# A change to a kernel

A Trainium2 kernel in Tile. Each change is traced through the code before it is run; then its result is given, and at the end why.

## The inputs

From the reference program:

~~~python
D_MODEL = 1024
BATCH = 1
SEQ = 256
DEPTH = 2
D_MIX = D_MODEL
D_RG = D_MIX // 2
RG_BLOCKS = 8
RG_BLOCK_W = D_RG // RG_BLOCKS
CONV_W = 4
RG_C = 8.0
GLA_HEADS = 4
GLA_VD = D_MIX - D_RG
GLA_KD = GLA_VD // 2
GLA_DK = GLA_KD // GLA_HEADS
GLA_DV = GLA_VD // GLA_HEADS
GLA_RANK = 16
GLA_TAU = 16.0
GLA_CHUNK = 64
D_IN = 2 * D_RG + 2 * GLA_KD + 2 * GLA_VD + GLA_RANK
D_FF = 2816
N_EXPERTS = 8
TOP_K = 2
N_DENSE = (DEPTH + 1) // 2
N_MOE = DEPTH // 2
EPS = 1e-6
kernel_name = "hybrid_rglru_gla_moe_adaln_trunk"
_drawn_inputs = setup_inputs
def setup_inputs(seed: int = 0) -> dict:
    key = jax.random.key(seed)
    ks = jax.random.split(key, 32)
    def nrm(k, shape, scale):
        return scale * jax.random.normal(k, shape, jnp.float32)
    a0 = jax.random.uniform(ks[13], (DEPTH, D_RG), jnp.float32, 0.9, 0.999)
    a_root = a0 ** (1.0 / RG_C)
    rg_lambda = jnp.log(a_root) - jnp.log1p(-a_root)
    return {
        "x": nrm(ks[0], (BATCH, SEQ, D_MODEL), 1.0),
        "c": nrm(ks[1], (BATCH, D_MODEL), 1.0),
        "ada_w": nrm(ks[2], (DEPTH, D_MODEL, 6 * D_MODEL), 0.5 * D_MODEL ** -0.5),
        "ada_b": nrm(ks[3], (DEPTH, 6 * D_MODEL), 0.01),
        "norm_mix_g": 1.0 + nrm(ks[4], (DEPTH, D_MODEL), 0.05),
        "norm_ffn_g": 1.0 + nrm(ks[5], (DEPTH, D_MODEL), 0.05),
        "w_in": nrm(ks[6], (DEPTH, D_MODEL, D_IN), D_MODEL ** -0.5),
        "rg_conv_w": nrm(ks[7], (DEPTH, CONV_W, D_RG), CONV_W ** -0.5),
        "rg_conv_b": nrm(ks[8], (DEPTH, D_RG), 0.01),
        "rg_wa": nrm(ks[9], (DEPTH, RG_BLOCKS, RG_BLOCK_W, RG_BLOCK_W), RG_BLOCK_W ** -0.5),
        "rg_ba": nrm(ks[10], (DEPTH, D_RG), 0.01),
        "rg_wx": nrm(ks[11], (DEPTH, RG_BLOCKS, RG_BLOCK_W, RG_BLOCK_W), RG_BLOCK_W ** -0.5),
        "rg_bx": nrm(ks[12], (DEPTH, D_RG), 0.01),
        "rg_lambda": rg_lambda,
        "gla_wg2": nrm(ks[14], (DEPTH, GLA_RANK, GLA_KD), GLA_RANK ** -0.5),
        "gla_bg": nrm(ks[15], (DEPTH, GLA_KD), 0.1),
        "gla_norm_g": 1.0 + nrm(ks[16], (DEPTH, GLA_DV), 0.05),
        "w_out": nrm(ks[17], (DEPTH, D_MIX, D_MODEL), D_MIX ** -0.5),
        "ffn_w1": nrm(ks[18], (N_DENSE, D_MODEL, D_FF), D_MODEL ** -0.5),
        "ffn_w3": nrm(ks[19], (N_DENSE, D_MODEL, D_FF), D_MODEL ** -0.5),
        "ffn_w2": nrm(ks[20], (N_DENSE, D_FF, D_MODEL), D_FF ** -0.5),
        "router_w": nrm(ks[21], (N_MOE, D_MODEL, N_EXPERTS), D_MODEL ** -0.5),
        "moe_w1": nrm(ks[22], (N_MOE, N_EXPERTS, D_MODEL, D_FF), D_MODEL ** -0.5),
        "moe_w3": nrm(ks[23], (N_MOE, N_EXPERTS, D_MODEL, D_FF), D_MODEL ** -0.5),
        "moe_w2": nrm(ks[24], (N_MOE, N_EXPERTS, D_FF, D_MODEL), D_FF ** -0.5),
        "final_g": 1.0 + nrm(ks[25], (D_MODEL,), 0.05),
    }
def setup_inputs(seed=0):
    import zlib
    import numpy as np
    out = dict(_drawn_inputs(seed))
    spreads = {}
    factors = {'rg_conv_b': 4.403, 'rg_ba': 64.0, 'rg_bx': 44.518, 'gla_bg': 3.915, 'gla_norm_g': 3.926}
    for name, (base, spread) in spreads.items():
        noise = np.random.default_rng([zlib.crc32(name.encode()), seed]).standard_normal(out[name].shape)
        drawn = base * np.exp(spread * noise) if base else spread * noise
        out[name] = __import__('jax').numpy.asarray(drawn.astype(out[name].dtype))
    for name, factor in factors.items():
        out[name] = (out[name] * factor).astype(out[name].dtype)
    return out
~~~

## The kernel

This version passes the check below. Parts that the changes do not touch are left out, as marked.

~~~python
from contextlib import ExitStack
import concourse.bass as bass
import concourse.tile as tile
from concourse import mybir
from concourse._compat import with_exitstack
from concourse.masks import make_identity
F32 = mybir.dt.float32
F32R = mybir.dt.float32r
I32 = mybir.dt.int32
AF = mybir.ActivationFunctionType
ALU = mybir.AluOpType
AX = mybir.AxisListType
PSUM = bass.MemoryType.PSUM
P = 128
SEQ, D, DEPTH = 256, 1024, 2
NT = SEQ // P
KD = D // P
DFF = 2816
KF = DFF // P
NE = 8
EPS = 1e-6
TAU = 16.0
RAW_BUFS = 6
SPLIT_BUFS = 5
_COLS = {}
def _plan_cols():
    off = 0
    for name, n in (
        ("nmg", 16), ("nfg", 16), ("cT", 8), ("convw", 32), ("convb", 8), ("ba", 8),
        ("bx", 8), ("lam", 8), ("bg", 4), ("glag", 2), ("rw", 64),
    ):
        _COLS[name] = (off, n)
        off += n
    return off
NCOLS = _plan_cols()
# ... lines 36 to 57 left out
):
    nc = tc.nc
    pe, dve, act, pool = nc.tensor, nc.vector, nc.scalar, nc.gpsimd
    cst = ctx.enter_context(tc.tile_pool(name="cst", bufs=1))
    wk = ctx.enter_context(tc.tile_pool(name="wk", bufs=2))
    rawp = ctx.enter_context(tc.tile_pool(name="rawp", bufs=RAW_BUFS))
    splp = ctx.enter_context(tc.tile_pool(name="splp", bufs=SPLIT_BUFS))
    psa = ctx.enter_context(tc.tile_pool(name="psa", bufs=4, space=PSUM))
    psb = ctx.enter_context(tc.tile_pool(name="psb", bufs=2, space=PSUM))
    psm = ctx.enter_context(tc.tile_pool(name="psm", bufs=2, space=PSUM))
    uid = [0]
    def nm(s):
        uid[0] += 1
        return f"{s}{uid[0]}"
    def pa():
        return psa.tile([P, 512], F32, tag="a", name=nm("pa"))
    def pb():
        return psb.tile([P, 512], F32, tag="b", name=nm("pb"))
    def pm():
        return psm.tile([P, 512], F32, tag="m", name=nm("pm"))
    def const(shape, dt, name):
        return cst.tile(shape, dt, tag=name, name=name)
    def load(ap):
        t = rawp.tile([P, 2048], F32, tag="raw", name=nm("raw"))
        nc.sync.dma_start(t[:], ap)
        return t
    def split(src, n=1024):
        hi = splp.tile([P, 1024], F32R, tag="whi", name=nm("whi"))
        lo = splp.tile([P, 1024], F32R, tag="wlo", name=nm("wlo"))
        act.activation(hi[:, :n], src, AF.Copy)
        dve.tensor_tensor(lo[:, :n], src, hi[:, :n].bitcast(F32), op=ALU.subtract)
        return hi, lo
    def mm3(ps, l_hi, l_lo, r_hi, r_lo, first, last):
        pe.matmul(ps, l_hi, r_hi, start=first, stop=False)
        pe.matmul(ps, l_hi, r_lo, start=False, stop=False)
        pe.matmul(ps, l_lo, r_hi, start=False, stop=last)
# ... lines 94 to 97 left out
    def col(name, i, n=1):
        o = _COLS[name][0] + i
        return cv[:, o:o + n]
    ident = const([P, P], F32, "ident")
# ... lines 102 to 108 left out
    cs = const([P, KD], F32, "cs")
    act.activation(cs[:], col("cT", 0, 8), AF.Silu)
    cact = const([P, KD, 32], F32, "cact")
    dve.tensor_copy(cact[:], cs[:].unsqueeze(2).to_broadcast([P, KD, 32]))
    lam = col("lam", 0, 8)
    spc = const([P, 8], F32, "spc")
    nspc = const([P, 8], F32, "nspc")
    e_ = const([P, 8], F32, "sp_e")
    s_ = const([P, 8], F32, "sp_s")
    q_ = const([P, 8], F32, "sp_q")
    act.activation(e_[:], lam, AF.Abs)
    act.activation(e_[:], e_[:], AF.Exp, scale=-1.0)
    dve.tensor_scalar(s_[:], e_[:], 2.0, None, op0=ALU.add)
    dve.reciprocal(s_[:], s_[:])
    dve.tensor_tensor(s_[:], s_[:], e_[:], op=ALU.mult)
    dve.tensor_tensor(q_[:], s_[:], s_[:], op=ALU.mult)
    dve.memset(e_[:], 1.0 / 19.0)
    for k in range(8, -1, -1):
        dve.tensor_tensor(e_[:], e_[:], q_[:], op=ALU.mult)
        dve.tensor_scalar(e_[:], e_[:], 1.0 / (2 * k + 1), None, op0=ALU.add)
    dve.tensor_tensor(e_[:], e_[:], s_[:], op=ALU.mult)
    dve.tensor_scalar(s_[:], lam, -1.0, 0.0, op0=ALU.mult, op1=ALU.max)
    dve.scalar_tensor_tensor(s_[:], e_[:], 2.0, s_[:], op0=ALU.mult, op1=ALU.add)
    dve.tensor_scalar(spc[:], s_[:], 8.0, None, op0=ALU.mult)
    dve.tensor_scalar(nspc[:], s_[:], -8.0, None, op0=ALU.mult)
    keep = const([P, SEQ], F32, "keep")
    pool.memset(keep[:], 1.0)
    pool.memset(keep[:].rearrange("p (c i) -> p c i", i=64)[:, :, 0:1], 0.0)
    cmf = const([P, P], F32, "cmf")
    pool.memset(cmf[:], 1.0)
    pool.affine_select(cmf[:], cmf[:], pattern=[[1, P]], compare_op=ALU.is_ge, fill=0.0,
                       base=0, channel_multiplier=-1)
    pool.memset(cmf[0:64, 64:128], 0.0)
    cmask = const([P, P], I32, "cmask")
    dve.tensor_copy(cmask[:], cmf[:])
    def transpose(o, i):
        pe.transpose(o, i, ident[:i.shape[0], :i.shape[0]])
    gate_m = const([P, D], F32, "gate_m")
    gate_f = const([P, D], F32, "gate_f")
    mod = {}
    def ada_group(layer, g):
        bias = wk.tile([P, 512], F32, tag="abias", name=nm("abias"))
        for j in range(4):
            o = g * 2048 + j * 512
            act.dma_start(bias[32 * j:32 * j + 32, :],
                          ada_b[layer:layer + 1, o:o + 512].to_broadcast([32, 512]))
        ps = pb()
        for k in range(KD):
            w = load(ada_w[layer, k * P:(k + 1) * P, g * 2048:(g + 1) * 2048])
            for j in range(4):
                pe.matmul(ps[32 * j:32 * j + 32, :], cact[:, k, :], w[:, j * 512:(j + 1) * 512],
                          start=(k == 0), stop=(k == KD - 1))
        row = wk.tile([P, 512], F32, tag="arow", name=nm("arow"))
        dve.tensor_tensor(row[:], ps[:], bias[:], op=ALU.add)
        kinds = (("sh_m", "sc_m"), ("gt_m", "sh_f"), ("sc_f", "gt_f"))[g]
        if any(kd[:2] != "gt" for kd in kinds):
            tp = pm()
            tv = tp[:].rearrange("p (b j) -> p b j", b=4)
            for b in range(4):
                transpose(tv[:, b, :], row[:, b * P:(b + 1) * P])
            for v, kd in enumerate(kinds):
                if kd[:2] == "gt":
                    continue
                m = cst.tile([P, KD], F32, tag=f"{kd}{layer}", name=f"{kd}{layer}")
                for jj in range(2):
                    c0 = 32 * (2 * v + jj)
                    dve.tensor_copy(m[:, 4 * jj:4 * jj + 4].unsqueeze(2), tv[:, :, c0:c0 + 1])
                if kd[:2] == "sc":
                    gn = col("nmg" if kd == "sc_m" else "nfg", 8 * layer, 8)
                    dve.scalar_tensor_tensor(m[:], m[:], 1.0, gn, op0=ALU.add, op1=ALU.mult)
                mod[kd, layer] = m
        for v, kd in enumerate(kinds):
            if kd[:2] != "gt":
                continue
            dst = gate_m if kd == "gt_m" else gate_f
            for jj in range(2):
                c0 = 32 * (2 * v + jj)
                bp = pm()
                pe.matmul(bp[:], ident[:, c0:c0 + 1].to_broadcast([P, P]), row[:], start=True, stop=True)
                act.activation(dst[:, jj * 512:(jj + 1) * 512], bp[:], AF.Copy)
    def rms(dst):
        ss = wk.tile([P, NT], F32, tag="ss", name=nm("ss"))
        for b in range(NT):
            act.activation(dst[:, b, :], xs[:, b, :], AF.Square, accum_out=ss[:, b:b + 1])
        dve.tensor_scalar(ss[:], ss[:], 1.0 / D, EPS, op0=ALU.mult, op1=ALU.add)
        rs = wk.tile([P, NT], F32, tag="rs", name=nm("rs"))
        pool.tensor_tensor(rs[:], ss[:], mhalf[:, :NT], op=ALU.pow)
        for b in range(NT):
            dve.tensor_scalar(dst[:, b, :], xs[:, b, :], rs[:, b:b + 1], None, op0=ALU.mult)
    def modulated(xn, a, b, use):
        for k in range(0, KD, 2):
            tp = pm()
            tv = tp[:].rearrange("p (k t) -> p k t", k=2)
            for kk in range(2):
                for t in range(NT):
                    transpose(tv[:, kk, t * P:(t + 1) * P], xn[:, t, (k + kk) * P:(k + kk + 1) * P])
            h = wk.tile([P, 2, SEQ], F32, tag="h32", name=nm("h32"))
            for kk in range(2):
                act.activation(h[:, kk, :], tv[:, kk, :], AF.Identity,
                               bias=b[:, k + kk:k + kk + 1], scale=a[:, k + kk:k + kk + 1])
            use(k, h)
    def hi_lo_into(hi, lo):
        def use(k, h):
            dve.tensor_copy(hi[:, k:k + 2, :], h[:])
            dve.tensor_tensor(lo[:, k:k + 2, :], h[:], hi[:, k:k + 2, :].bitcast(F32), op=ALU.subtract)
        return use
    def wide(tag):
        return cst.tile([P, KD, SEQ], F32R, tag=tag, name=nm(tag))
    def stationary_pair(ps, unit, h_hi, h_lo):
        parts = [split(unit[:, 0:1024]), split(unit[:, 1024:2048])]
        pv = ps.rearrange("p (b t) -> p b t", b=2)
        for b in range(2):
            for k in range(KD):
                hi, lo = parts[k // 4]
                o = (k % 4) * 256 + b * P
                wh, wl = hi[:, o:o + P], lo[:, o:o + P]
                pe.matmul(pv[:, b, :], wh, h_hi[:, k, :], start=(k == 0), stop=False)
                pe.matmul(pv[:, b, :], wh, h_lo[:, k, :], start=False, stop=False)
                pe.matmul(pv[:, b, :], wl, h_hi[:, k, :], start=False, stop=(k == KD - 1))
        return pv
    def residual(units, kt, l_hi, l_lo, gate):
        acc = [[pb(), pb()], [pa(), pa()]]
        n = 2 * len(units)
        for u, ap in enumerate(units):
            w = load(ap)
            for i in range(2):
                k = kt(2 * u + i)
                hi, lo = split(w[:, i * 1024:(i + 1) * 1024])
                for t in range(NT):
                    for c in range(2):
                        mm3(acc[t][c][:], l_hi[:, k, t * P:(t + 1) * P], l_lo[:, k, t * P:(t + 1) * P],
                            hi[:, c * 512:(c + 1) * 512], lo[:, c * 512:(c + 1) * 512],
                            2 * u + i == 0, 2 * u + i == n - 1)
        for t in range(NT):
            for c in range(2):
                s = slice(c * 512, (c + 1) * 512)
                y = wk.tile([P, 512], F32, tag="y", name=nm("y"))
                dve.tensor_tensor(y[:], acc[t][c][:], gate[:, s], op=ALU.mult)
                dve.tensor_tensor(xs[:, t, s], xs[:, t, s], y[:], op=ALU.add)
    def mixer(layer, before_out):
        xn = cst.tile([P, NT, D], F32, tag="xn", name=nm("xn"))
        rms(xn)
        h_hi, h_lo = wide("wide_hi"), wide("wide_lo")
        modulated(xn, mod["sc_m", layer], mod["sh_m", layer], hi_lo_into(h_hi, h_lo))
        with tc.tile_pool(name=f"mix{layer}", bufs=1) as mp:
            def mt(shape, name, dt=F32):
                return mp.tile(shape, dt, tag=name, name=f"{name}{layer}")
            bda, bdx = mt([P, 4, P], "bda"), mt([P, 4, P], "bdx")
            for bd, w in ((bda, wa), (bdx, wx)):
                pool.memset(bd[:], 0.0)
                for p in range(2):
                    act.dma_start(bd[64 * p:64 * p + 64, :, 64 * p:64 * p + 64],
                                  w[layer, p::2].rearrange("g d e -> d g e"))
            wg = mt([16, 256], "wg")
            act.dma_start(wg[:], wg2[layer])
            fw = mt([P, P], "fw")
            act.dma_start(fw[:], winf[layer])
            fhi, flo = mt([P, P], "fhi", F32R), mt([P, P], "flo", F32R)
            act.activation(fhi[:], fw[:], AF.Copy)
            dve.tensor_tensor(flo[:], fw[:], fhi[:].bitcast(F32), op=ALU.subtract)
            ps = pa()
# ... lines 270 to 279 left out
            for b in range(2):
                bgc = col("bg", 2 * layer + b)
                act.activation(ya[:, b, :], pv[:, b, :], AF.Abs, bias=bgc)
                dve.tensor_scalar(lf[:, b, :], pv[:, b, :], bgc, 0.0, op0=ALU.add, op1=ALU.min)
            act.activation(ya[:], ya[:], AF.Exp, scale=-1.0)
            act.activation(ya[:], ya[:], AF.Ln, bias=one[:])
            dve.tensor_tensor(lf[:], lf[:], ya[:], op=ALU.subtract)
            for b in range(2):
                dve.tensor_tensor_scan(cum[:, b, :], keep[:], lf[:, b, :], 0.0, op0=ALU.mult, op1=ALU.add)
            def chunks(t):
                return t[:].rearrange("p b (c i) -> p (b c) i", i=64)
            e1, e2, e3, e4 = (mt([P, 2, SEQ], f"e{i}") for i in range(4))
            cc = chunks(cum)
            dve.tensor_tensor(chunks(ya), cc, cc[:, :, 31:32].to_broadcast([P, 8, 64]), op=ALU.subtract)
            dve.tensor_tensor(chunks(lf), cc, cc[:, :, 63:64].to_broadcast([P, 8, 64]), op=ALU.subtract)
            act.activation(e1[:], ya[:], AF.Exp, scale=1.0 / TAU)
            act.activation(e2[:], ya[:], AF.Exp, scale=-1.0 / TAU)
            act.activation(e3[:], lf[:], AF.Exp, scale=-1.0 / TAU)
            act.activation(e4[:], cum[:], AF.Exp, scale=1.0 / TAU)
            dec = mt([P, 8], "dec")
            dve.tensor_copy(dec[:].unsqueeze(2), chunks(e4)[:, :, 63:64])
            ps = pa()
            pv = stationary_pair(ps[:], load(win[layer, 0]), h_hi, h_lo)
            dve.tensor_tensor(e2[:], e2[:], pv, op=ALU.mult)
            dve.tensor_tensor(e3[:], e3[:], pv, op=ALU.mult)
            kloc, kend = e2, e3
            ps = pa()
            pv = stationary_pair(ps[:], load(win[layer, 1]), h_hi, h_lo)
            dve.scalar_tensor_tensor(e1[:], e1[:], 0.125, pv, op0=ALU.mult, op1=ALU.mult)
            dve.scalar_tensor_tensor(e4[:], e4[:], 0.125, pv, op0=ALU.mult, op1=ALU.mult)
            qloc, qint = e1, e4
            tp = pm()
            tv = tp[:].rearrange("p (t b c) -> p t b c", t=2, b=2)
            for t in range(NT):
                for b in range(2):
                    transpose(tv[:, t, b, :], kend[:, b, t * P:(t + 1) * P])
            kn = mt([P, 2, 2, P], "ya")
            act.activation(kn[:], tv, AF.Copy)
            st = mt([P, 2, 4, P], "st")
            pool.memset(st[:], 0.0)
            sc = [pm(), pm()]
            for b in range(2):
                for t in range(NT):
                    for h in range(2):
                        r = slice(64 * h, 64 * h + 64)
                        pe.matmul(sc[h][:].rearrange("p (n i) -> p n i", n=4)[:, 2 * b + t, :],
                                  kloc[r, b, t * P:(t + 1) * P], qloc[r, b, t * P:(t + 1) * P],
                                  start=True, stop=True)
            for h in range(2):
                dve.copy_predicated(st[:, h], cmask[:].unsqueeze(1).to_broadcast([P, 4, P]),
                                    sc[h][:].rearrange("p (n i) -> p n i", n=4))
            xp = mt([P, 4, SEQ + 4], "xp")
            pool.memset(xp[:, :, 0:3], 0.0)
            u = mt([P, 4, SEQ], "u")
            for i in range(2):
                ps = pa()
                pv = stationary_pair(ps[:], load(win[layer, 2 + i]), h_hi, h_lo)
                act.activation(xp[:, 2 * i:2 * i + 2, 3:3 + SEQ], pv, AF.Copy)
                for g in (2 * i, 2 * i + 1):
                    cw = lambda tap: col("convw", 16 * layer + 4 * tap + g)
                    dve.tensor_scalar(u[:, g, :], xp[:, g, 0:SEQ], cw(0), col("convb", 4 * layer + g),
                                      op0=ALU.mult, op1=ALU.add)
                    for tap in range(1, 4):
                        dve.scalar_tensor_tensor(u[:, g, :], xp[:, g, tap:tap + SEQ], cw(tap), u[:, g, :],
                                                 op0=ALU.mult, op1=ALU.add)
            r_, i_ = mt([P, 4, SEQ], "r_"), mt([P, 4, SEQ], "i_")
            for dst, bd, bn in ((r_, bda, "ba"), (i_, bdx, "bx")):
                for i in range(2):
                    ps = pa()
                    pv = ps[:].rearrange("p (b t) -> p b t", b=2)
                    for b in range(2):
                        g = 2 * i + b
                        pe.matmul(pv[:, b, :], bd[:, g, :], u[:, g, :], start=True, stop=True)
                    for b in range(2):
                        g = 2 * i + b
                        act.activation(dst[:, g, :], pv[:, b, :], AF.Sigmoid, bias=col(bn, 4 * layer + g))
            th = mt([P, 4, SEQ + 4], "xp")[:, :, :SEQ]
            for g in range(4):
                act.activation(th[:, g, :], r_[:, g, :], AF.Tanh, scale=spc[:, 4 * layer + g:4 * layer + g + 1])
            for g in range(4):
                act.activation(r_[:, g, :], r_[:, g, :], AF.Exp, scale=nspc[:, 4 * layer + g:4 * layer + g + 1])
            dve.tensor_tensor(u[:], u[:], i_[:], op=ALU.mult)
            act.activation(i_[:], r_[:], AF.Square)
            dve.scalar_tensor_tensor(th, i_[:], 1.0, th, op0=ALU.add, op1=ALU.mult)
            act.activation(th, th, AF.Sqrt)
            dve.memset(th[:, :, 0:1], 1.0)
            dve.tensor_tensor(u[:], u[:], th, op=ALU.mult)
            for g in range(4):
                dve.tensor_tensor_scan(i_[:, g, :], r_[:, g, :], u[:, g, :], 0.0, op0=ALU.mult, op1=ALU.add)
            def natural(u0, dst, func):
                ps = [pa(), pa()]
                for i in range(2):
                    w = load(win[layer, u0 + i])
                    for j in range(2):
                        hi, lo = split(w[:, j * 1024:(j + 1) * 1024])
                        for kk in range(2):
                            k = 4 * i + 2 * j + kk
                            s = slice(kk * 512, (kk + 1) * 512)
                            for t in range(NT):
                                ts_ = slice(t * P, (t + 1) * P)
                                mm3(ps[t][:], h_hi[:, k, ts_], h_lo[:, k, ts_], hi[:, s], lo[:, s],
                                    k == 0, k == KD - 1)
                for t in range(NT):
                    act.activation(dst[:, t, :], ps[t][:], func)
            vg = cst.tile([P, NT, D], F32, tag="xn", name=nm("vg"))
            v, gl = vg[:, :, 0:512], vg[:, :, 512:1024]
            natural(4, v, AF.Copy)
            ups = [pm(), pm()]
            uv = [t_[:].rearrange("p (c b e) -> p c b e", c=2, b=2) for t_ in ups]
            for c in range(3):
                t, r = c // 2, slice(64 * (c % 2), 64 * (c % 2) + 64)
                for b in range(2):
                    for h in range(2):
                        pe.matmul(uv[c % 2][64 * h:64 * h + 64, c // 2, b, :],
                                  kn[r, t, b, 64 * h:64 * h + 64],
                                  v[r, t, (2 * b + h) * P:(2 * b + h + 1) * P], start=True, stop=True)
            sta = mt([P, 4, 2, P], "sta")
            pool.memset(sta[:, 0], 0.0)
            dve.tensor_copy(sta[:, 1], uv[0][:, 0])
            for c in range(1, 3):
                for b in range(2):
                    dve.scalar_tensor_tensor(sta[:, c + 1, b, :], sta[:, c, b, :], dec[:, 4 * b + c:4 * b + c + 1],
                                             uv[c % 2][:, c // 2, b, :], op0=ALU.mult, op1=ALU.add)
            gg = mt([P, 4, SEQ], "gg")
            for i in range(2):
                ps = pa()
                pv = stationary_pair(ps[:], load(win[layer, 6 + i]), h_hi, h_lo)
                act.activation(gg[:, 2 * i:2 * i + 2, :], pv, AF.Gelu_apprx_tanh)
            ops = [pm(), pm()]
            ov = [o[:].rearrange("p (t b e) -> p t b e", t=2, b=2) for o in ops]
            for h in range(2):
                r = slice(64 * h, 64 * h + 64)
                for t in range(NT):
                    for b in range(2):
                        for c in (2 * t, 2 * t + 1):
                            pe.matmul(ov[h][64 * (c % 2):64 * (c % 2) + 64, t, b, :],
                                      qint[r, b, c * 64:(c + 1) * 64], sta[r, c, b, :],
                                      start=True, stop=False)
                        pe.matmul(ov[h][:, t, b, :], st[:, h, 2 * b + t, :],
                                  v[:, t, (2 * b + h) * P:(2 * b + h + 1) * P], start=False, stop=True)
            on = mt([P, NT, 4, P], "on")
            onp = on[:].rearrange("p t (b h) e -> p h t b e", h=2)
# ... lines 422 to 430 left out
            for h in range(2):
                for t in range(NT):
                    dve.tensor_tensor(onp[:, h, t], ov[h][:, t],
                                      rsv[:, h, t].unsqueeze(2).to_broadcast([P, 2, P]), op=ALU.mult)
            natural(8, gl, AF.Silu)
            onf = on[:].rearrange("p t h e -> p t (h e)")
            dve.tensor_tensor(onf, onf, gl, op=ALU.mult)
            m_hi, m_lo = wide("wide_hi"), wide("wide_lo")
            dve.tensor_tensor(gg[:], gg[:], i_[:], op=ALU.mult)
            act.activation(m_hi[:, 0:4, :], gg[:], AF.Copy)
            dve.tensor_tensor(m_lo[:, 0:4, :], gg[:], m_hi[:, 0:4, :].bitcast(F32), op=ALU.subtract)
            gcol = col("glag", layer)
            for b in range(2):
                tp = pm()
                tv = tp[:].rearrange("p (h t) -> p h t", h=2)
                for h in range(2):
                    for t in range(NT):
                        transpose(tv[:, h, t * P:(t + 1) * P], on[:, t, 2 * b + h, :])
                o = slice(4 + 2 * b, 6 + 2 * b)
                act.activation(m_hi[:, o, :], tv, AF.Copy, scale=gcol)
                dve.scalar_tensor_tensor(m_lo[:, o, :], tv, gcol, m_hi[:, o, :].bitcast(F32),
                                         op0=ALU.mult, op1=ALU.subtract)
            before_out()
            residual([wout[layer, i] for i in range(4)], lambda k: k, m_hi, m_lo, gate_m)
    def dense(layer):
        xn = cst.tile([P, NT, D], F32, tag="xn", name=nm("xn"))
        rms(xn)
        h_hi, h_lo = wide("wide_hi"), wide("wide_lo")
        modulated(xn, mod["sc_f", layer], mod["sh_f", layer], hi_lo_into(h_hi, h_lo))
        with tc.tile_pool(name="ffn", bufs=1) as fp:
            a_hi = fp.tile([P, KF, SEQ], F32R, tag="a_hi", name="a_hi")
            a_lo = fp.tile([P, KF, SEQ], F32R, tag="a_lo", name="a_lo")
            for u in range(11):
                p1, p3 = pa(), pa()
                stationary_pair(p1[:], load(f1[u]), h_hi, h_lo)
                s = wk.tile([P, 512], F32, tag="s", name=nm("s"))
                act.activation(s[:], p1[:], AF.Silu)
                stationary_pair(p3[:], load(f3[u]), h_hi, h_lo)
                dve.tensor_tensor(s[:], s[:], p3[:], op=ALU.mult)
                o = slice(2 * u, 2 * u + 2)
                sv = s[:].rearrange("p (b t) -> p b t", b=2)
                act.activation(a_hi[:, o, :], sv, AF.Copy)
                dve.tensor_tensor(a_lo[:, o, :], sv, a_hi[:, o, :].bitcast(F32), op=ALU.subtract)
            residual([f2[i] for i in range(11)], lambda k: k, a_hi, a_lo, gate_f)
    def experts(layer):
        A, B = mod["sc_f", layer], mod["sh_f", layer]
        xn = cst.tile([P, NT, D], F32, tag="xn", name=nm("xn"))
        rms(xn)
        ep = ctx.enter_context(tc.tile_pool(name="moe", bufs=1))
        def et(shape, name, dt=F32, bufs=1):
            return ep.tile(shape, dt, tag=name, name=nm(name), bufs=bufs)
        lg = pa()
        def route(k, h):
            for kk in range(2):
                pe.matmul(lg[:NE, :SEQ], col("rw", 8 * (k + kk), 8), h[:, kk, :],
                          start=(k + kk == 0), stop=(k + kk == KD - 1))
        modulated(xn, A, B, route)
        lgs = et([NE, SEQ], "lgs")
        act.activation(lgs[:], lg[:NE, :SEQ], AF.Copy)
        tp = pm()
        tv = tp[:, :NT * NE].rearrange("p (t e) -> p t e", t=NT)
        for t in range(NT):
# ... lines 493 to 500 left out
        for t in range(NT):
# ... lines 502 to 505 left out
            dve.tensor_tensor(eq_[:, t], eq_[:, t], tri8[:], op=ALU.mult)
        dve.tensor_tensor(gt_[:], gt_[:], eq_[:], op=ALU.add)
        rank = et([P, NT, NE], "rank")
        dve.tensor_reduce(rank[:], gt_[:], axis=AX.X, op=ALU.add)
        sel = et([P, NT, NE], "sel")
        dve.tensor_scalar(sel[:], rank[:], 2.0, None, op0=ALU.is_lt)
        mx = et([P, NT], "mx")
        dve.tensor_reduce(mx[:], l[:], axis=AX.X, op=ALU.max)
        gates = et([P, NT, NE], "gates")
        dve.tensor_tensor(gates[:], l[:], mx[:].unsqueeze(2).to_broadcast([P, NT, NE]), op=ALU.subtract)
        act.activation(gates[:], gates[:], AF.Exp)
        dve.tensor_tensor(gates[:], gates[:], sel[:], op=ALU.mult)
        den = et([P, NT], "den")
        dve.tensor_reduce(den[:], gates[:], axis=AX.X, op=ALU.add)
        dve.reciprocal(den[:], den[:])
        dve.tensor_tensor(gates[:], gates[:], den[:].unsqueeze(2).to_broadcast([P, NT, NE]), op=ALU.mult)
        tri = et([P, P], "tri")
        pool.memset(tri[:], 1.0)
        pool.affine_select(tri[:], tri[:], pattern=[[1, P]], compare_op=ALU.is_gt, fill=0.0,
                           base=0, channel_multiplier=-1)
        ones = et([P, P], "ones")
        pool.memset(ones[:], 1.0)
        pp = pm()
        pv = pp[:, :NT * NE].rearrange("p (t e) -> p t e", t=NT)
        pe.matmul(pv[:, 0, :], tri[:], sel[:, 0, :], start=True, stop=True)
        pe.matmul(pv[:, 1, :], ones[:], sel[:, 0, :], start=True, stop=False)
        pe.matmul(pv[:, 1, :], tri[:], sel[:, 1, :], start=False, stop=True)
        pos = et([P, NT, NE], "pos")
        dve.scalar_tensor_tensor(pos[:], pv, 1.0, sel[:], op0=ALU.add, op1=ALU.mult)
        cnt_ps = pm()
        for t in range(NT):
            pe.matmul(cnt_ps[:, :NE], ones[:], sel[:, t, :], start=(t == 0), stop=(t == NT - 1))
        cnt = et([P, 1], "cnt")
        dve.tensor_reduce(cnt[:], cnt_ps[:, :NE], axis=AX.X, op=ALU.max)
        dve.tensor_scalar(cnt[:], cnt[:], float(P), None, op0=ALU.is_gt)
        over = et([P, 1], "over", I32)
        dve.tensor_copy(over[:], cnt[:])
        iota_i = et([P, P], "iota_i", I32)
        pool.iota(iota_i[:], pattern=[[1, P]], base=1, channel_multiplier=0)
        iota = et([P, P], "iota")
        dve.tensor_copy(iota[:], iota_i[:])
        y = et([P, NT, D], "y")
        def one_hot(e, base):
            sh = pos
            if base:
                sh = et([P, NT, NE], "pos2")
                dve.tensor_scalar(sh[:], pos[:], -float(base), None, op0=ALU.add)
            oh = et([P, NT, P], "oh", bufs=2)
            for t in range(NT):
                dve.tensor_scalar(oh[:, t, :], iota[:], sh[:, t, e:e + 1], None, op0=ALU.is_equal)
            return oh
        xe = {}
        def prepare(e):
            oh = one_hot(e, 0)
            side = "wide_hi" if e % 2 == 0 else "wide_lo"
            both = cst.tile([P, KD, SEQ], F32R, tag=side, name=nm("xe"))
            x_hi, x_lo = both[:, :, 0:P], both[:, :, P:2 * P]
            for q in range(2):
                gp = pm()
                gv = gp[:].rearrange("p (k s) -> p k s", k=4)
                for kk in range(4):
                    k = 4 * q + kk
                    for t in range(NT):
                        pe.matmul(gv[:, kk, :], xn[:, t, k * P:(k + 1) * P], oh[:, t, :],
                                  start=(t == 0), stop=(t == NT - 1))
                h = wk.tile([P, 4, P], F32, tag="h32", name=nm("xe32"))
                for kk in range(4):
                    k = 4 * q + kk
                    act.activation(h[:, kk, :], gv[:, kk, :], AF.Identity, bias=B[:, k:k + 1], scale=A[:, k:k + 1])
                s = slice(4 * q, 4 * q + 4)
                dve.tensor_copy(x_hi[:, s, :], h[:])
                dve.tensor_tensor(x_lo[:, s, :], h[:], x_hi[:, s, :].bitcast(F32), op=ALU.subtract)
            tp = pm()
            tv = tp[:, :SEQ].rearrange("p (t s) -> p t s", t=NT)
            for t in range(NT):
                transpose(tv[:, t, :], oh[:, t, :])
            oht = et([P, NT, P], "oht", F32R, bufs=2)
            act.activation(oht[:], tv, AF.Copy)
            xe[e] = (x_hi, x_lo, oht)
        a_hi = et([P, KF, P], "a_hi", F32R)
        a_lo = et([P, KF, P], "a_lo", F32R)
        def turn(c, a):
            n = 4 if c < 5 else 2
            tp = pm()
            tv = tp[:].rearrange("p (b s) -> p b s", b=4)
            for b in range(n):
                transpose(tv[:, b, :], a[:, b * P:(b + 1) * P])
            o = slice(4 * c, 4 * c + n)
            act.activation(a_hi[:, o, :], tv[:, :n, :], AF.Copy)
            dve.tensor_tensor(a_lo[:, o, :], tv[:, :n, :], a_hi[:, o, :].bitcast(F32), op=ALU.subtract)
        def inner(e, c):
# ... lines 597 to 619 left out
            a = wk.tile([P, 512], F32, tag="s", name=nm("s"))
# ... lines 621 to 623 left out
        def outer(e):
            acc = [pb(), pb()]
            for u in range(11):
                w = load(m2[e, u])
                for i in range(2):
                    k = 2 * u + i
                    hi, lo = split(w[:, i * 1024:(i + 1) * 1024])
                    for c in range(2):
                        s = slice(c * 512, (c + 1) * 512)
                        mm3(acc[c][:], a_hi[:, k, :], a_lo[:, k, :], hi[:, s], lo[:, s], k == 0, k == KF - 1)
            return acc
        def scatter(e, acc):
            oht = xe[e][2]
            for c in range(2):
                o_hi = et([P, 512], "o_hi", F32R, bufs=2)
                o_lo = et([P, 512], "o_lo", F32R, bufs=2)
                act.activation(o_hi[:], acc[c][:], AF.Copy)
                dve.tensor_tensor(o_lo[:], acc[c][:], o_hi[:].bitcast(F32), op=ALU.subtract)
                s = slice(c * 512, (c + 1) * 512)
                for t in range(NT):
                    sp = pm()
                    pe.matmul(sp[:], oht[:, t, :], o_hi[:], start=True, stop=False)
                    pe.matmul(sp[:], oht[:, t, :], o_lo[:], start=False, stop=True)
                    gcol = gates[:, t, e:e + 1]
                    if e == 0:
                        dve.tensor_scalar(y[:, t, s], sp[:], gcol, None, op0=ALU.mult)
                    else:
                        dve.scalar_tensor_tensor(y[:, t, s], sp[:], gcol, y[:, t, s], op0=ALU.mult, op1=ALU.add)
        prepare(0)
        done = None
        for e in range(NE):
            last = None
            for c in range(6):
                a = inner(e, c)
                if c == 0 and done is not None:
                    scatter(*done)
                if last is not None:
                    turn(c - 1, last)
                last = a
# ... lines 663 to 668 left out
        with tc.If(flag > 0):
            for e in range(NE):
                oh = one_hot(e, P)
                h = cst.tile([P, KD, SEQ], F32, tag="wide_hi", name=nm("xo"))[:, :, 0:P]
# ... lines 673 to 691 left out
                for c in range(6):
# ... lines 693 to 702 left out
                    a = wk.tile([P, 512], F32, tag="s", name=nm("s"))
# ... lines 704 to 719 left out
                for c in range(2):
                    o = wk.tile([P, 512], F32, tag="y", name=nm("oo"))
                    act.activation(o[:], acc[c][:], AF.Copy)
                    s = slice(c * 512, (c + 1) * 512)
                    for t in range(NT):
                        sp = pm()
                        pe.matmul(sp[:], oht[:, t, :], o[:], start=True, stop=True)
                        dve.scalar_tensor_tensor(y[:, t, s], sp[:], gates[:, t, e:e + 1], y[:, t, s],
                                                 op0=ALU.mult, op1=ALU.add)
        fgt = et([P, D], "fgt")
        act.dma_start(fgt[:], fg.to_broadcast([P, D]))
        for t in range(NT):
            dve.tensor_tensor(y[:, t, :], y[:, t, :], gate_f[:], op=ALU.mult)
            dve.tensor_tensor(xs[:, t, :], xs[:, t, :], y[:, t, :], op=ALU.add)
        rms(y)
        for t in range(NT):
            dve.tensor_tensor(y[:, t, :], y[:, t, :], fgt[:], op=ALU.mult)
            nc.sync.dma_start(out[t * P:(t + 1) * P, :], y[:, t, :])
    ada_group(0, 0)
    def rest0():
        ada_group(0, 1)
        ada_group(0, 2)
    def rest1():
        ada_group(1, 1)
        ada_group(1, 2)
    mixer(0, rest0)
    ada_group(1, 0)
    dense(0)
    mixer(1, rest1)
    experts(1)
def _layouts(np, a):
    f = np.ascontiguousarray
    def cols8(v):
        v = v.reshape(-1, P)
        return v.T
    def k_units(w, cols):
        w = w.reshape(KD, P, -1, 256)
        return w.transpose(2, 1, 0, 3).reshape(-1, P, 2048)
    def half_units(w):
        w = w.reshape(2, 4, P, -1, 512)
        return w.transpose(3, 0, 2, 1, 4).reshape(-1, P, 2048)
    def row_units(w):
        return w.reshape(-1, 2, P, 1024).transpose(0, 2, 1, 3).reshape(-1, P, 2048)
    cols = np.concatenate([
        cols8(a["norm_mix_g"]), cols8(a["norm_ffn_g"]), cols8(a["c"]), cols8(a["rg_conv_w"]),
        cols8(a["rg_conv_b"]), cols8(a["rg_ba"]), cols8(a["rg_bx"]), cols8(a["rg_lambda"]),
        cols8(a["gla_bg"]), cols8(a["gla_norm_g"]),
        a["router_w"][0].reshape(KD, P, NE).transpose(1, 0, 2).reshape(P, KD * NE),
    ], axis=1)
    def win_units(w):
        return np.concatenate([
            k_units(w[:, 1280:1536], 256),
            k_units(w[:, 1024:1280], 256),
            k_units(w[:, 0:512], 512),
            half_units(w[:, 1536:2048]),
            k_units(w[:, 512:1024], 512),
            half_units(w[:, 2048:2560]),
        ])
    def moe_units(w):
        return np.concatenate([half_units(w[:, :2560]), k_units(w[:, 2560:], 256)])
    return {
        "x": f(a["x"].reshape(SEQ, D)),
        "cols": f(cols),
        "ada_w": f(a["ada_w"]),
        "ada_b": f(a["ada_b"]),
        "win": np.stack([win_units(w) for w in a["w_in"]]),
        "winf": f(a["w_in"][:, :, 2560:].reshape(DEPTH, KD, P, 16).transpose(0, 2, 1, 3).reshape(DEPTH, P, P)),
        "wa": f(a["rg_wa"]),
        "wx": f(a["rg_wx"]),
        "wg2": f(a["gla_wg2"]),
        "wout": np.stack([row_units(w) for w in a["w_out"]]),
        "f1": f(k_units(a["ffn_w1"][0], DFF)),
        "f3": f(k_units(a["ffn_w3"][0], DFF)),
        "f2": f(row_units(a["ffn_w2"][0])),
        "m1": np.stack([moe_units(w) for w in a["moe_w1"][0]]),
        "m3": np.stack([moe_units(w) for w in a["moe_w3"][0]]),
        "m2": np.stack([row_units(w) for w in a["moe_w2"][0]]),
        "fg": f(a["final_g"].reshape(1, D)),
    }
def kernel(**inputs):
# ... lines 800 to 807 left out
    for name, a in laid.items():
        arrays[f"in_{name}_dram"] = a
        args.append(nc.dram_tensor(f"in_{name}_dram", a.shape, _mybir.dt.from_np(a.dtype), kind="ExternalInput").ap())
    args.append(nc.dram_tensor("out_0_dram", (SEQ, D), F32, kind="ExternalOutput").ap())
# ... lines 812 to 816 left out
~~~

## The check

Each version is built for the chip and then run in the instruction-level simulator with its race detector on. The run must end, and the outputs must be finite and agree with the reference within bounds. A version can fail by a data race, a semaphore race, a deadlock, NaN or inf, wrong values, a read of memory that it has not written, or a refusal by the build. The simulator fills memory that was never written with NaN and refuses most reads of bytes that still belong to an earlier tile. Tile gives a tile its slot at its first write; tiles of one tag take their slots in the order in which the code first writes them, while other ready work may be reordered; a deadlock over slots is found when the kernel is built.

## Change 1, to the kernel above

~~~diff
--- before.py
+++ after.py
@@ -131,6 +131,8 @@
     dve.scalar_tensor_tensor(s_[:], e_[:], 2.0, s_[:], op0=ALU.mult, op1=ALU.add)
     dve.tensor_scalar(spc[:], s_[:], 8.0, None, op0=ALU.mult)
     dve.tensor_scalar(nspc[:], s_[:], -8.0, None, op0=ALU.mult)
+    ones = const([P, P], F32, "ones")
+    pool.memset(ones[:], 1.0)
     keep = const([P, SEQ], F32, "keep")
     pool.memset(keep[:], 1.0)
     pool.memset(keep[:].rearrange("p (c i) -> p c i", i=64)[:, :, 0:1], 0.0)
@@ -146,18 +148,34 @@
     gate_m = const([P, D], F32, "gate_m")
     gate_f = const([P, D], F32, "gate_f")
     mod = {}
-    def ada_group(layer, g):
+    def ada_group(layer, g, on_dve=False):
         bias = wk.tile([P, 512], F32, tag="abias", name=nm("abias"))
         for j in range(4):
             o = g * 2048 + j * 512
             act.dma_start(bias[32 * j:32 * j + 32, :],
                           ada_b[layer:layer + 1, o:o + 512].to_broadcast([32, 512]))
-        ps = pb()
+        if on_dve:
+            acc = cst.tile([P, 2048], F32, tag="xn", name=nm("aacc"))
+        else:
+            ps = pb()
         for k in range(KD):
             w = load(ada_w[layer, k * P:(k + 1) * P, g * 2048:(g + 1) * 2048])
+            if on_dve:
+                if k == 0:
+                    dve.tensor_scalar(acc[:], w[:], cs[:, 0:1], None, op0=ALU.mult)
+                else:
+                    dve.scalar_tensor_tensor(acc[:], w[:], cs[:, k:k + 1], acc[:], op0=ALU.mult, op1=ALU.add)
+            else:
+                for j in range(4):
+                    pe.matmul(ps[32 * j:32 * j + 32, :], cact[:, k, :], w[:, j * 512:(j + 1) * 512],
+                              start=(k == 0), stop=(k == KD - 1))
+            if k < KD - 1:
+                yield
+        if on_dve:
+            ps = pb()
             for j in range(4):
-                pe.matmul(ps[32 * j:32 * j + 32, :], cact[:, k, :], w[:, j * 512:(j + 1) * 512],
-                          start=(k == 0), stop=(k == KD - 1))
+                pe.matmul(ps[32 * j:32 * j + 32, :], ones[:, 0:32], acc[:, j * 512:(j + 1) * 512],
+                          start=True, stop=True)
         row = wk.tile([P, 512], F32, tag="arow", name=nm("arow"))
         dve.tensor_tensor(row[:], ps[:], bias[:], op=ALU.add)
         kinds = (("sh_m", "sc_m"), ("gt_m", "sh_f"), ("sc_f", "gt_f"))[g]
@@ -178,14 +196,26 @@
                     dve.scalar_tensor_tensor(m[:], m[:], 1.0, gn, op0=ALU.add, op1=ALU.mult)
                 mod[kd, layer] = m
         for v, kd in enumerate(kinds):
-            if kd[:2] != "gt":
-                continue
-            dst = gate_m if kd == "gt_m" else gate_f
-            for jj in range(2):
-                c0 = 32 * (2 * v + jj)
-                bp = pm()
-                pe.matmul(bp[:], ident[:, c0:c0 + 1].to_broadcast([P, P]), row[:], start=True, stop=True)
-                act.activation(dst[:, jj * 512:(jj + 1) * 512], bp[:], AF.Copy)
+            if kd[:2] == "gt":
+                rows[kd, layer] = (row, 64 * v)
+        yield
+    rows = {}
+    def gate(kind, layer, dst):
+        row, c0 = rows[kind, layer]
+        for jj in range(2):
+            bp = pm()
+            pe.matmul(bp[:], ident[:, c0 + 32 * jj:c0 + 32 * jj + 1].to_broadcast([P, P]), row[:],
+                      start=True, stop=True)
+            act.activation(dst[:, jj * 512:(jj + 1) * 512], bp[:], AF.Copy)
+    queue = []
+    def fill(n):
+        while n > 0 and queue:
+            if next(queue[0], "end") == "end":
+                queue.pop(0)
+            else:
+                n -= 1
+    def rest():
+        fill(1000)
     def rms(dst):
         ss = wk.tile([P, NT], F32, tag="ss", name=nm("ss"))
         for b in range(NT):
@@ -214,6 +244,10 @@
         return use
     def wide(tag):
         return cst.tile([P, KD, SEQ], F32R, tag=tag, name=nm(tag))
+    def load_fill(ap, n):
+        t = load(ap)
+        fill(n)
+        return t
     def stationary_pair(ps, unit, h_hi, h_lo):
         parts = [split(unit[:, 0:1024]), split(unit[:, 1024:2048])]
         pv = ps.rearrange("p (b t) -> p b t", b=2)
@@ -245,7 +279,7 @@
                 y = wk.tile([P, 512], F32, tag="y", name=nm("y"))
                 dve.tensor_tensor(y[:], acc[t][c][:], gate[:, s], op=ALU.mult)
                 dve.tensor_tensor(xs[:, t, s], xs[:, t, s], y[:], op=ALU.add)
-    def mixer(layer, before_out):
+    def mixer(layer, per_unit):
         xn = cst.tile([P, NT, D], F32, tag="xn", name=nm("xn"))
         rms(xn)
         h_hi, h_lo = wide("wide_hi"), wide("wide_lo")
@@ -299,12 +333,12 @@
             dec = mt([P, 8], "dec")
             dve.tensor_copy(dec[:].unsqueeze(2), chunks(e4)[:, :, 63:64])
             ps = pa()
-            pv = stationary_pair(ps[:], load(win[layer, 0]), h_hi, h_lo)
+            pv = stationary_pair(ps[:], load_fill(win[layer, 0], per_unit), h_hi, h_lo)
             dve.tensor_tensor(e2[:], e2[:], pv, op=ALU.mult)
             dve.tensor_tensor(e3[:], e3[:], pv, op=ALU.mult)
             kloc, kend = e2, e3
             ps = pa()
-            pv = stationary_pair(ps[:], load(win[layer, 1]), h_hi, h_lo)
+            pv = stationary_pair(ps[:], load_fill(win[layer, 1], per_unit), h_hi, h_lo)
             dve.scalar_tensor_tensor(e1[:], e1[:], 0.125, pv, op0=ALU.mult, op1=ALU.mult)
             dve.scalar_tensor_tensor(e4[:], e4[:], 0.125, pv, op0=ALU.mult, op1=ALU.mult)
             qloc, qint = e1, e4
@@ -333,7 +367,7 @@
             u = mt([P, 4, SEQ], "u")
             for i in range(2):
                 ps = pa()
-                pv = stationary_pair(ps[:], load(win[layer, 2 + i]), h_hi, h_lo)
+                pv = stationary_pair(ps[:], load_fill(win[layer, 2 + i], per_unit), h_hi, h_lo)
                 act.activation(xp[:, 2 * i:2 * i + 2, 3:3 + SEQ], pv, AF.Copy)
                 for g in (2 * i, 2 * i + 1):
                     cw = lambda tap: col("convw", 16 * layer + 4 * tap + g)
@@ -369,7 +403,7 @@
             def natural(u0, dst, func):
                 ps = [pa(), pa()]
                 for i in range(2):
-                    w = load(win[layer, u0 + i])
+                    w = load_fill(win[layer, u0 + i], per_unit)
                     for j in range(2):
                         hi, lo = split(w[:, j * 1024:(j + 1) * 1024])
                         for kk in range(2):
@@ -403,7 +437,7 @@
             gg = mt([P, 4, SEQ], "gg")
             for i in range(2):
                 ps = pa()
-                pv = stationary_pair(ps[:], load(win[layer, 6 + i]), h_hi, h_lo)
+                pv = stationary_pair(ps[:], load_fill(win[layer, 6 + i], per_unit), h_hi, h_lo)
                 act.activation(gg[:, 2 * i:2 * i + 2, :], pv, AF.Gelu_apprx_tanh)
             ops = [pm(), pm()]
             ov = [o[:].rearrange("p (t b e) -> p t b e", t=2, b=2) for o in ops]
@@ -450,9 +484,10 @@
                 act.activation(m_hi[:, o, :], tv, AF.Copy, scale=gcol)
                 dve.scalar_tensor_tensor(m_lo[:, o, :], tv, gcol, m_hi[:, o, :].bitcast(F32),
                                          op0=ALU.mult, op1=ALU.subtract)
-            before_out()
+            rest()
+            gate("gt_m", layer, gate_m)
             residual([wout[layer, i] for i in range(4)], lambda k: k, m_hi, m_lo, gate_m)
-    def dense(layer):
+    def dense(layer, per_unit):
         xn = cst.tile([P, NT, D], F32, tag="xn", name=nm("xn"))
         rms(xn)
         h_hi, h_lo = wide("wide_hi"), wide("wide_lo")
@@ -462,15 +497,17 @@
             a_lo = fp.tile([P, KF, SEQ], F32R, tag="a_lo", name="a_lo")
             for u in range(11):
                 p1, p3 = pa(), pa()
-                stationary_pair(p1[:], load(f1[u]), h_hi, h_lo)
+                stationary_pair(p1[:], load_fill(f1[u], per_unit), h_hi, h_lo)
                 s = wk.tile([P, 512], F32, tag="s", name=nm("s"))
                 act.activation(s[:], p1[:], AF.Silu)
-                stationary_pair(p3[:], load(f3[u]), h_hi, h_lo)
+                stationary_pair(p3[:], load_fill(f3[u], per_unit), h_hi, h_lo)
                 dve.tensor_tensor(s[:], s[:], p3[:], op=ALU.mult)
                 o = slice(2 * u, 2 * u + 2)
                 sv = s[:].rearrange("p (b t) -> p b t", b=2)
                 act.activation(a_hi[:, o, :], sv, AF.Copy)
                 dve.tensor_tensor(a_lo[:, o, :], sv, a_hi[:, o, :].bitcast(F32), op=ALU.subtract)
+            rest()
+            gate("gt_f", layer, gate_f)
             residual([f2[i] for i in range(11)], lambda k: k, a_hi, a_lo, gate_f)
     def experts(layer):
         A, B = mod["sc_f", layer], mod["sh_f", layer]
@@ -523,8 +560,6 @@
         pool.memset(tri[:], 1.0)
         pool.affine_select(tri[:], tri[:], pattern=[[1, P]], compare_op=ALU.is_gt, fill=0.0,
                            base=0, channel_multiplier=-1)
-        ones = et([P, P], "ones")
-        pool.memset(ones[:], 1.0)
         pp = pm()
         pv = pp[:, :NT * NE].rearrange("p (t e) -> p t e", t=NT)
         pe.matmul(pv[:, 0, :], tri[:], sel[:, 0, :], start=True, stop=True)
@@ -650,6 +685,7 @@
                     else:
                         dve.scalar_tensor_tensor(y[:, t, s], sp[:], gcol, y[:, t, s], op0=ALU.mult, op1=ALU.add)
         prepare(0)
+        gate("gt_f", layer, gate_f)
         done = None
         for e in range(NE):
             last = None
@@ -735,17 +771,13 @@
         for t in range(NT):
             dve.tensor_tensor(y[:, t, :], y[:, t, :], fgt[:], op=ALU.mult)
             nc.sync.dma_start(out[t * P:(t + 1) * P, :], y[:, t, :])
-    ada_group(0, 0)
-    def rest0():
-        ada_group(0, 1)
-        ada_group(0, 2)
-    def rest1():
-        ada_group(1, 1)
-        ada_group(1, 2)
-    mixer(0, rest0)
-    ada_group(1, 0)
-    dense(0)
-    mixer(1, rest1)
+    for _ in ada_group(0, 0):
+        pass
+    queue += [ada_group(0, 1), ada_group(0, 2)]
+    mixer(0, 2)
+    queue += [ada_group(1, g, True) for g in range(3)]
+    dense(0, 1)
+    mixer(1, 0)
     experts(1)
 def _layouts(np, a):
     f = np.ascontiguousarray
~~~

### Trace

1. Hunks in order.
- `ones` becomes a `cst` constant, memset on `pool`.
- `ada_group` becomes a generator of 8 steps. With `on_dve` it accumulates into `acc`, a `cst` tile [P, 2048] of tag "xn", then four matmuls into `pb()`.
- The gate broadcast moves into `gate()`, which reads `row` (pool `wk`, tag "arow", bufs=2) later. `queue`, `fill` and `rest` are new.
- `load_fill` loads a "raw" tile, then runs n generator steps.
- `mixer` uses `load_fill` at ten loads, then `rest()` and `gate("gt_m")`.
- `dense` uses `load_fill` at 22 loads, then `rest()` and `gate("gt_f")`.
- `experts` loses its own `ones` and calls `gate("gt_f", 1)` after `prepare(0)`.
- Driver: group (0,0) runs whole, (0,1) and (0,2) are queued into `mixer(0, 2)`, three DVE groups of layer 1 into `dense(0, 1)`.

2. Step count. A group yields after k=0..6 and once after its tail: 8 steps. The "end" result pops without lowering n. `mixer(0, 2)` offers 10 loads × 2 = 20 steps for 16 needed. Loads 1-4 run (0,1), with its tail at load 4 (`win[0,3]`). Loads 5-8 run (0,2), with its tail at load 8 (`win[0,7]`). `dense(0,1)` offers 22 of 24 steps: (1,0) ends at fill 8, (1,1) at fill 16, and `rest()` finishes k=6 and k=7 with the tail of (1,2). The queue is empty for `mixer(1, 0)`.

3. Names. `rows` is assigned after the def but before any generator runs. `mod["sc_f",0]` and `mod["sh_f",0]` exist before `dense(0)`. All layer 1 entries exist by the end of `dense(0)`. Inside `residual` the parameter `gate` shadows the function and is only indexed. `c0 + 32*jj` with `64*v` equals the old `32*(2v+jj)`: gt_m has v=0, giving 0 and 32; gt_f has v=1, giving 64 and 96. The indices agree.

4. Raw slots, bufs=6. `t = load(ap)` is followed by two more loads before `split` reads `t`: three live tiles at most per call. The fill loads are read by their own matmuls or DVE ops, which need `ps` or `acc` only. Six slots cover this.

5. Tag "b", 2 slots. In the mixer the generator holds one `ps` from k=0 to its tail, and the printed mixer lines use `pb()` only in `residual`, after `rest()`. In `dense` the `ps` is written and read inside one step. No cycle arises here.

6. Tag "m", 2 slots, at the tails. At load 4 the pair `sc` has its last readers, `copy_predicated`, earlier in the code, and they need nothing from the tail. At load 8 `ups` has been read by the `sta` updates; `ops` is created after the `gg` loop. In `dense` no "m" tile stays open across a fill. The transposes `tp` can therefore get a slot.

7. Tag "xn", one slot. Is `acc` able to take it inside `dense`? The dense `xn` is last read by the transposes in `modulated`, before the first fill. `acc` is 2048×4 = 8192 bytes per partition, the same as [P, 2, 1024] fp32. Each `acc` is released by its four `ones` matmuls before the next group's `k == 0` write. The last is consumed in `rest()`, before `mixer(1)` writes `xn`. The chain is linear.

8. The DVE path. `tensor_scalar` at k=0 writes all of `acc` from `w` and the pointer `cs[:, 0:1]`; later steps add `w*cs[:,k]`. Both SBUF inputs start at partition 0. `ones[:, 0:32]` as the stationary operand [128, 32] sums over partitions into partitions 32j..32j+31, one quadrant per group, each with `start=True`. The result is the sum over k and p of c·w, the old value. `ones` is written by the early memset.

9. Tag "arow", 2 slots, layer 0. Rows in write order: R1=(0,0), R2=(0,1), R3=(0,2), R4=(1,0), R5=(1,1), R6=(1,2).
- R1 is read only by its transposes and is freed at once.
- R2 is held until `gate("gt_m", 0)` at the end of `mixer(0)`. R3 takes R1's slot.
- R3 is held until `gate("gt_f", 0)` at the end of `dense(0)`.
- R4 is written at dense fill 8 into R2's slot, free by then. Its kinds are sh_m and sc_m, so its transposes free it.
- R5 is written at fill 16 into R4's slot. It is held until `gate("gt_m", 1)` at the end of `mixer(1)`.

10. R6 is written in `rest()` of `dense`, by `dve.tensor_tensor(row[:], ps[:], bias[:])`. Both slots are live: R3 and R5. Does that close a cycle? R3's remaining readers are the two matmuls of `gate("gt_f", 0)`, written just after `rest()`. They read `ident` and R3, both ready, and do not read R6. If Tile issues them ahead of R6's tail, R3 is released and R6 takes the slot. What could block them is a slot or the destination.

11. The destination `gate_f` is a `const` tile, first written here: `act.activation(dst[...], bp[:])` has no earlier reader to wait on, and the tag has a single tile.

12. The slot: `bp = pm()` has tag "m". In the code, the tail of (1,2) has kinds sc_f and gt_f, so it creates `tp = pm()` and writes it by `transpose(tv[:, b, :], row[:, b*P:(b+1)*P])` with `row` = R6. That first write stands before the first write of `bp` in `gate("gt_f", 0)`. Tiles of one tag are first written in code order, so `bp` cannot be written before `tp`, even with an "m" slot free. The chain is:
- `bp` matmul waits for the first write of `tp`;
- `tp` transposes wait for R6;
- R6 waits for an "arow" slot, from R3 or R5;
- R3 is released only after both `bp` matmuls of `gate("gt_f", 0)`.

13. The other exit is R5. Its release needs `gate("gt_m", 1)`, whose `bp` tiles are also tag "m" and come later still in code order, behind the same `tp`. Neither slot can free. The cycle is closed on every schedule.

14. Remaining places. "abias" (2 slots): each `bias` is read in its own tail, one group at a time. `gate("gt_f", 1)` in `experts` reads R6 and rewrites `gate_f` after the reads in the dense `residual`, tracked on one tile. The parts of `inner` and `kernel` that are left out do not enter the chain in step 12.

15. Weighing. Arithmetic, operands and tags "raw", "b", "xn" close. The one fault is three long-lived "arow" rows (R3, R5, R6) against `bufs=2`, with the reordering escape shut by the write order of tag "m". It is a slot cycle, met when the kernel is built, before any simulated value. The forecast is a deadlock at the write of R6 in `rest()` of `dense(0)`.

Verdict before the run: it deadlocks (chance of passing: 4 in 100).

### Result

The version deadlocked.

~~~text
DeadlockException: Deadlock detected!
Tile pb356_2848 (needed by I-2860, InstMatmult from kernel.py::91) is waiting for a slot of tag 'b' of pool 'psb' (bufs=2); all of that tag's slots are held by pb350_2825, pb355_2847.
Tile arow351_2830 (needed by I-2831, InstTensorTensor from kernel.py::180) is waiting for a slot of tag 'arow' of pool 'wk' (bufs=2); all of that tag's slots are held by arow104_934, arow295_2357.
Tile whi372_2937 (needed by I-2939, InstActivation from kernel.py::87) is waiting for a slot of tag 'whi' of pool 'splp' (bufs=5); all of that tag's slots are held by whi360_2853, whi362_2869, whi365_2887, whi367_2903, whi370_2921.
Tile raw399_3123 (needed by I-3124, InstDMACopy from kernel.py::82) is waiting for a slot of tag 'raw' of pool 'rawp' (bufs=6); all of that tag's slots are held by raw369_2919, raw374_2953, raw379_2987, raw384_3021, raw389_3055, raw394_3089.
If the tiles on a line above must be live at the same time, raise bufs= for their tag or give some of them another tag.
  line 844, in kernel: with _tile.TileContext(nc) as tc:
~~~

## Trying a fix

Steps 10 to 13 found it: arow351_2830 is R6, and arow104_934 and arow295_2357 are R3 and R5. A repair must release R3 before R6's tail; broadcasting `gate_f` before `rest()` does so without another buffer. The mixer's queue is empty at its own `rest()`.

~~~diff
--- before.py
+++ after.py
@@ -507,6 +507,6 @@
                 act.activation(a_hi[:, o, :], sv, AF.Copy)
                 dve.tensor_tensor(a_lo[:, o, :], sv, a_hi[:, o, :].bitcast(F32), op=ALU.subtract)
+            gate("gt_f", layer, gate_f)
             rest()
-            gate("gt_f", layer, gate_f)
             residual([f2[i] for i in range(11)], lambda k: k, a_hi, a_lo, gate_f)
     def experts(layer):
~~~

The two `bp` tiles now precede the `tp` of group (1,2) in tag "m" and need only R3 and `ident`, so R3 is released and R6 takes its slot; R5 and R6 then fill the two slots. `rows["gt_f", 0]` exists since `mixer(0)`, and no SBUF is added. The remaining risk is a later fault that the deadlock hid, such as a race or wrong values in the `on_dve` path, which step 8 found sound. Chance of passing: 88 in 100.

The patched version passed the check.

The run confirms that releasing R3 before R6's add ends the wait; the patched version was not run on a chip. For the check it cures the fault and keeps every part of the change; R6's add now waits for R3's two broadcasts. "A repair must release R3 before R6's tail" is too strong: a third "arow" slot would serve R6 too, though its 2,048 bytes per partition fit in the about 208 KiB of SBUF only if another buffer shrinks, and no run tested it.

## Why change 1 failed

The deciding rule is Tile's, stated with the check: tiles of one tag are first written in code order, so the `bp` tiles that would release R3 could not pass the `tp` that reads R6. The message lists only waits for a slot, and this is a wait for the order of first writes. The patch only moves `gate` ahead of `rest()`, "m" is the one tag that both write, and the version passes, which bears the link out. Before the change each `row` was fully read inside its own `ada_group`, so two slots were enough.

On a chip. The build stops while the instructions are being ordered, so no program exists and nothing reaches a chip.

The trace in hindsight. Steps 9, 10 and 12 decided it. Steps 5 and 6 rested partly on the left-out lines of `mixer` containing no held PSUM tile; the message's "b" wait is downstream of the "arow" wait, so step 5 stands. The patched version keeps the DVE path and the "xn" chain unchanged, and its pass bears out steps 7 and 8 for the simulator.

To carry over. When a change defers the reader of a pooled tile, list each tile of that tag with its last reader and count how many are live at each new write against `bufs`. If the count exceeds it, test whether the releasing reader itself depends on the waiting tile, for instance through its data, through a slot that it needs and that is freed only behind the waiting tile, or through a tile that it writes whose tag has an earlier first write that depends on the waiting tile.
